# Transformer block: gated convolution, forget-gated attention and gated feed-forward, with RMS norms

A Trainium2 kernel in Tile, and a series of changes to it. Each change is traced through the code, then its result is given.

The kernel normalises eight row tiles of 128 rows, transposes them on the tensor engine, and projects them with weights split into a high and a low F32R part, so that a product is accumulated from `hh`, `lh` and `hl` passes. Strassen-style block products serve the large matrices, and intermediates such as `c_dram`, `qk_dram` and `ya_dram` pass through DRAM. Attention runs as 24 steps that overlap score, row maximum, transpose and `pv_pair` work, with the cumulative forget sums broadcast from `c_dram`. Tiles share slots by tag, and a slot is freed when all accesses of its tile are done. Tracked reads and writes order the engines, while `strict`, `pinned` and `ahead` set scheduling preferences around them.

## The inputs

The reference program's inputs, by name, type and shape:

~~~text
x: float32 [1, 1024, 1024]
norm_mix_pre: float32 [1, 1024]
norm_mix_post: float32 [1, 1024]
w_in: float32 [1, 1024, 5128]
b_f: float32 [1, 8]
conv_w: float32 [1, 3, 512]
w_branch: float32 [1, 2, 512, 1024]
w_out: float32 [1, 1024, 1024]
norm_ffn_pre: float32 [1, 1024]
norm_ffn_post: float32 [1, 1024]
w_gate_up: float32 [1, 1024, 5632]
w_down: float32 [1, 2816, 1024]
~~~

## The kernel

This version passes the check below. Parts that the changes do not touch are left out, as marked.

~~~python
from collections import defaultdict, deque
from contextlib import ExitStack
from types import SimpleNamespace
import concourse.bass as bass
import concourse.tile as tile
from concourse import mybir
from concourse.masks import make_identity, make_upper_triangular
from concourse._compat import with_exitstack
F32 = mybir.dt.float32
F32R = mybir.dt.float32r
AF = mybir.ActivationFunctionType
ALU = mybir.AluOpType
PSUM = bass.MemoryType.PSUM
DRAM = bass.MemoryType.DRAM
P = 128
S = 1024
D = 1024
KT = D // P
ST = S // P
NC = 512
H = 8
HD = 64
AW = 512
FH = 2816
NF = FH // P
NK = NF // 2
NG = (NK + 1) // 2
EPS = 1e-6
BIG = 1e30
C_Q, C_K, C_V = 0, 512, 1024
C_GB, C_GC, C_HC = 1544, 2056, 2568
C_GATE_C, C_GATE_A = 3080, 4104
VF = AW + H
HV = VF // 2
TAIL = 4
NPRE = 11
# ... lines 37 to 54 left out
):
# ... lines 56 to 59 left out
        def __init__(self, name):
            self.name, self.engine = name, getattr(bass_nc, name)
# ... lines 62 to 78 left out
    def pool(name, bufs=1, side="left", space=None):
        kw = dict(name=name, bufs=bufs)
        if space is not DRAM:
            kw["reuse_waits"] = "tile"
        if space is not None:
            kw["space"] = space
        else:
            kw["side"] = side
        stack = ExitStack()
        ctx.callback(stack.close)
        return stack.enter_context(tc.tile_pool(**kw)), stack.close
    def f32(ap):
        return ap.bitcast(F32)
    def add(o, a, b):
        nc.vector.tensor_tensor(o, a, b, op=ALU.add)
    def sub(o, a, b):
        nc.vector.tensor_tensor(o, a, b, op=ALU.subtract)
    def mul(o, a, b):
        nc.vector.tensor_tensor(o, a, b, op=ALU.mult)
    def pinned(call, *names):
        was, strict[0] = strict[0], names
        call()
        strict[0] = was
    def ahead(call, by=80):
        with tc.high_priority(offset=by):
            call()
    def copy(o, a):
        nc.scalar.activation(o, a, AF.Copy)
    def split(hi, lo, src):
        copy(hi, src)
        sub(lo, src, f32(hi))
# ... lines 110 to 117 left out
    stat.tile([P, 56], F32, name="pad", bufs=1)
    dpool, _ = pool("dram", space=DRAM)
    c_dram = dpool.tile([H, S], F32, name="c_dram")
    v_dram = dpool.tile([S, AW], F32, name="v_dram")
    x2_dram = dpool.tile([S, D], F32, name="x2_dram")
    qk_dram = [dpool.tile([2, P, S], F32, name=f"qk_dram{j}") for j in range(4)]
    ya_dram = [dpool.tile([P, S], F32, name=f"ya_dram{m}") for m in range(4)]
    a_dram = {
        o: [dpool.tile([2, P, NC], F32, name=f"a_dram{o}{g}") for g in range(NG)]
        for o in ("A11", "A12", "A22", "S1", "S2", "S3", "S4")
    }
    pre_dram = [dpool.tile([2, P, NC], F32, name=f"pre_dram{f}") for f in range(NPRE)]
    ri_dram = [dpool.tile([2, S], F32, name=f"ri_dram{j}") for j in range(4)]
    wo_dram = dpool.tile([4, 4, P, 2, NC], F32, name="wo_dram")
    sg_dram = [dpool.tile([2, P, S], F32, name=f"sg_dram{d}") for d in range(8)]
    cw = cpool.tile([P, 4, 4], F32, name="cw")[:, :3, :]
    bf = cpool.tile([P, 2 * H], F32, name="bf")[:, :H]
    ff = cpool.tile([P, ST, H], F32, name="ff")
    ident = cpool.tile([P, P], F32, name="ident")
    make_identity(bass_nc, ident)
    tri = cpool.tile([P, P], F32, name="tri")
    make_upper_triangular(bass_nc, tri)
    ones = cpool.tile([P, P], F32, name="ones")
    nc.vector.memset(ones, 1.0)
    mask = cpool.tile([P, P], F32, name="mask")
    def bcast_row(row, p, **kw):
        g = p.tile([P, row.shape[-1]], F32, **kw)
        nc.sync.dma_start(g, row.partition_broadcast(P))
        return g
    def st_tile(name, w=1):
        return stat.tile([P, w], F32, tag=name, name=name)
    def rms_scale(ssq, rest=None, tile_=st_tile, w=1):
        return rms_finish(*rms_root(ssq, rest, tile_, w), tile_, w)
    def rms_root(ssq, rest=None, tile_=st_tile, w=1):
        va, sq = (tile_(n, w) for n in ("va", "sq"))
        eps = -0.5 * EPS if rest is None else rest[1]
        nc.vector.tensor_scalar(va, ssq, -0.5 / D, eps, op0=ALU.mult, op1=ALU.add)
        if rest is None:
            nc.scalar.activation(sq, va, AF.Sqrt, scale=-2.0)
        else:
            nc.scalar.activation(sq, ssq, AF.Sqrt, scale=1.0 / D, bias=rest[0])
        return va, sq
    def rms_finish(va, sq, tile_=st_tile, w=1):
        r0 = tile_("r0", w)
        nc.vector.reciprocal(r0, sq)
        t0, r1 = (tile_(n, w) for n in ("t0", "r1"))
        if w == 1:
            nc.vector.scalar_tensor_tensor(t0, r0, va, r0, op0=ALU.mult, op1=ALU.mult)
        else:
            mul(t0, r0, va)
            mul(t0, t0, r0)
        nc.vector.scalar_tensor_tensor(r1, t0, 1.5, r0, op0=ALU.add, op1=ALU.mult)
        return r1
    zp, z_close = pool("z", side="right")
    def z_tile(name, dt=F32, w=S):
        return zp.tile([P, S], dt, tag="z", name=name, bufs=2)[:, :w]
    h_pool, h_close = pool("h1", side="right")
    def h_pair(name, shape):
        return [h_pool.tile(shape, F32R, name=f"{name}{t}") for t in "hl"]
# ... lines 177 to 183 left out
    ap.tile([P, 32], F32, name="pad")
# ... lines 185 to 187 left out
    def load_x(st):
        xt = ax.tile([P, D], F32, tag="x", name="xt", bufs=3)
        nc.sync.dma_start(xt, x2d[st * P : (st + 1) * P, :])
        return xt
    wrs = []
    def vf_tile(tag="vf", dt=F32):
        return ap.tile([P, VF + 8], dt, tag=tag, name=tag, bufs=6)[:, :VF]
    def wv_tile():
        k = len(wrs)
        wrs.append(
            ax.tile([P, VF], F32, tag="wr", name="wr", bufs=4) if k < 4 else vf_tile()
        )
    def load_wv(k):
        nc.sync.dma_start(wrs[k], win[k * P : (k + 1) * P, C_V : C_V + VF])
    strict[0] = engines
    ap.tile([P, D], F32, tag="hn", name="room", bufs=2)
# ... lines 204 to 206 left out
    gm = ax.tile([P, D], F32, name="gm")
# ... lines 208 to 220 left out
    wvh, wvl = (
        av.tile([P, KT, 2, HV + 12], F32R, name=n)[:, :, :, :HV] for n in ("wvh", "wvl")
    )
    spin = psa.tile([P, 4, P], F32, tag="mm", name="spin")
    for _ in range(33):
        nc.tensor.transpose(spin[:, 0, :], ident, ident)
    def split_wv(k, halves="hl"):
        wr = wrs[k].rearrange("p (n c) -> p n c", n=2)
        if "h" in halves:
            copy(wvh[:, k], wr)
        if "l" in halves:
            sub(wvl[:, k], wr, f32(wvh[:, k]))
    def norm_sum(st):
        xt = xq.popleft()
        hn = ap.tile([P, D], F32, tag="hn", name="hn", bufs=2)
        ssq = st_tile("ssq")
        nc.scalar.activation(hn, xt, AF.Square, accum_out=ssq)
        return xt, hn, ssq
    def norm_rest(st, xt, hn, rs):
        for c in (n1, n2) if st < 2 else (slice(0, D),):
            pinned(
                lambda: nc.vector.scalar_tensor_tensor(
                    hn[:, c], xt[:, c], rs, gm[:, c], op0=ALU.mult, op1=ALU.mult
                ),
                *(strict[0] or ("vector",)),
            )
        if st + 3 < ST:
            xq.append(load_x(st + 3))
        return hn
    def norm(st):
        xt, hn, ssq = norm_sum(st)
        return norm_rest(st, xt, hn, rms_scale(ssq))
    hraw = ah.tile([P, KT, NC], F32, name="hraw")
    def turned(hn, q):
        tp = psa.tile([P, 4, P], F32, tag="mm", name="tp")
        for k in range(4):
            kt = 4 * q + k
            nc.tensor.transpose(tp[:, k, :], hn[:, kt * P : (kt + 1) * P], ident)
        return tp
    def upper(st, tps):
        ss = slice(st * P, (st + 1) * P)
        ops = [tuple(t[:, :, ss] for t in b) for b in (hB11, hB21)]
        def rest():
            for q in range(2):
                copy(hraw[:, 4 * q : 4 * q + 4, ss], tps[q])
        return ops, rest
    def turn(st, hn):
        sl = st % 4
        ss = slice(sl * P, (sl + 1) * P)
        tps = [turned(hn, q) for q in range(2)]
        if st < 4:
            ops, rest = upper(st, tps)
            for op, tp in zip(ops, tps):
                split(*op, tp)
            return ops, rest
        b12, b12h, b12l = (
            vf_tile(dt=dt)[:, :NC].rearrange("p (a b) -> p a b", b=P) for dt in (F32, F32R, F32R)
        )
        split(b12h, b12l, tps[0])
        bot = [t[:, :, ss] for t in hB22]
        split(*bot, tps[1])
        copy(b12, tps[0])
        def rest():
            t12, t34 = (
                z_tile(n).rearrange("p (t k s) -> p t k s", t=2, k=4) for n in ("t12", "t34")
            )
            sub(t12[:, 0], b12, hraw[:, 0:4, ss])
            sub(t12[:, 1], tps[1], t12[:, 0])
            sub(t34[:, 0], tps[1], b12)
            sub(t34[:, 1], hraw[:, 4:8, ss], t12[:, 1])
            for o, t in ((hT12, t12), (hT34, t34)):
                pinned(lambda: split(*(x[:, :, :, ss] for x in o), t), "vector")
        return [(b12h, b12l), bot], rest
    def w0_tiles():
        return [
            w0.tile([P, KT, P], dt, tag=n, name=n, bufs=1)
            for n, dt in (("r0", F32), ("h0", F32R), ("l0", F32R))
        ]
    PASSES = dict(hh=(0, wvh), lh=(1, wvh), hl=(0, wvl))
    def v_bank():
        return psa.tile([P, 2, NC], F32, tag="pv", name="pv", bufs=2)
    def v_mm(pv, ops, k, which, start=False, stop=False):
        half, w = PASSES[which]
        for n in range(2):
            nc.tensor.matmul(
                pv[:, n, :HV], ops[k // 4][half][:, k % 4, :], w[:, k, n, :],
                start=start, stop=stop,
            )
    def v_out(st, pv):
        vs = av.tile([P, VF + 8], F32, tag="vs", name="vs", bufs=2)[:, :VF]
        copy(vs.rearrange("p (n c) -> p n c", n=2), pv[:, :, :HV])
        nc.gpsimd.dma_start(v_dram[st * P : (st + 1) * P, :], vs[:, :AW])
        return lambda: add(ff[:, st, :], vs[:, AW:VF], bf)
    def v_tile(st, ops, first=None):
        pv = v_bank()
        for k in range(KT):
            src = ops[k // 4]
            for n in range(2):
                mm3(
                    pv[:, n, :HV],
                    (src[0][:, k % 4, :], src[1][:, k % 4, :]),
                    (wvh[:, k, n, :], wvl[:, k, n, :]),
                    k == 0,
                    k == KT - 1,
                )
        if first is not None:
            first()
        v_out(st, pv)()
    def high(op, tp):
        copy(op[0], tp)
    def low(op, tp):
        sub(op[1], tp, f32(op[0]))
    def norm_halves():
        xt = xq.popleft()
        hn = ap.tile([P, D], F32, tag="hn", name="hn", bufs=2)
        sa, sb, rest, neg = (st_tile(n) for n in ("ssq", "nm", "nm", "nm"))
        nc.scalar.activation(hn[:, n1], xt[:, n1], AF.Square, accum_out=sa)
        nc.vector.tensor_tensor_reduce(
            hn[:, n2], xt[:, n2], xt[:, n2], 1.0, 0.0, op0=ALU.mult, op1=ALU.add,
            accum_out=sb,
        )
        nc.vector.tensor_scalar(rest, sb, 1.0 / D, EPS, op0=ALU.mult, op1=ALU.add)
        nc.vector.tensor_scalar(neg, sb, -0.5 / D, -0.5 * EPS, op0=ALU.mult, op1=ALU.add)
        return xt, hn, rms_scale(sa, (rest, neg))
    *one, rs0 = norm_halves()
    split_wv(0, "h")
    hn0 = norm_rest(0, *one, rs0)
    split_wv(0, "l")
    tp0 = [turned(hn0, q) for q in range(2)]
    op0, rest0 = upper(0, tp0)
    high(op0[0], tp0[0])
    low(op0[0], tp0[0])
    split_wv(1, "h")
    split_wv(1, "l")
    high(op0[1], tp0[1])
    one = norm_sum(1)
    nc.vector.tensor_copy(wvh[:, 2], wrs[2].rearrange("p (n c) -> p n c", n=2))
    root = rms_root(one[2])
    split_wv(3, "h")
    for k in range(4, KT):
        split_wv(k, "h")
    rs1 = rms_finish(*root)
    hn1 = norm_rest(1, *one[:2], rs1)
    pv0 = v_bank()
    def v0(k, which, **kw):
        v_mm(pv0, op0, k, which, **kw)
    low(op0[1], tp0[1])
    split_wv(2, "l")
    for k in range(2):
        v0(k, "hh", start=k == 0)
    v0(0, "hl")
    for k in range(2):
        v0(k, "lh")
    v0(1, "hl")
    for k in (2, 3):
        v0(k, "hh")
        v0(k, "lh")
    for k in (4, 5):
        v0(k, "hh")
    tp1 = [turned(hn1, q) for q in range(2)]
    for k in (4, 5):
        v0(k, "lh")
    for k in (6, 7):
        for which in ("hh", "lh"):
            v0(k, which)
    v0(2, "hl")
    op1, rest1 = upper(1, tp1)
    for k in (3, 4):
        split_wv(k, "l")
        v0(k, "hl")
    high(op1[0], tp1[0])
    low(op1[0], tp1[0])
    high(op1[1], tp1[1])
    split_wv(5, "l")
    low(op1[1], tp1[1])
    for k in (6, 7):
        split_wv(k, "l")
    pv1 = v_bank()
    def v1(k, which, **kw):
        v_mm(pv1, op1, k, which, **kw)
    for which in ("hh", "lh", "hl"):
        for k in range(4):
            v1(k, which, start=which == "hh" and k == 0)
    v0(5, "hl")
    for which in ("hh", "lh"):
        for k in range(4, KT):
            v1(k, which)
    rest0()
    hn = norm(2)
    three = norm_sum(3)
    three = norm_rest(3, *three[:2], rms_scale(three[2]))
    cur = turn(2, hn)
    for k in (6, 7):
        v0(k, "hl", stop=k == 7)
    ff0 = v_out(0, pv0)
    rest1()
    for k in range(4, KT):
        v1(k, "hl", stop=k == 7)
    hn = three
    ff1 = v_out(1, pv1)
    ff0()
    ff1()
    sub(mask, tri, ident)
    nc.vector.tensor_scalar(mask, mask, BIG, None, op0=ALU.mult)
    strict[0] = ("vector", "scalar")
    for st in range(2, ST):
        ops, rest = cur
        if st < 4:
            rest()
        if st + 1 < ST:
            cur = turn(st + 1, hn)
        if st + 2 < ST:
            hn = norm(st + 2)
        if st == 3:
            pinned(
                lambda: nc.sync.dma_start(cw, conv_w[0].rearrange("t (c p) -> p t c", p=P)),
                "sync",
            )
        if st + 3 == ST:
            ax_close()
            w0, w0_close = pool("w0", side="right")
            r0, h0, l0 = w0_tiles()
            nc.sync.dma_start(r0, win[:, C_Q : C_Q + P].rearrange("(k p) m -> p k m", p=P))
            split(h0, l0, r0)
        if st + 1 == ST:
            strict[0] = ("vector", "scalar")
        v_tile(st, ops, rest if st + 1 == ST else None)
        if 4 <= st < ST - 1:
            rest()
        if st > 2:
            strict[0] = ()
    ah_close()
    av_close()
# ... lines 454 to 456 left out
    def flat(t):
        return t.rearrange("p a b -> p (a b)")
    def kblk(t):
        return t.rearrange("p (a b) -> p a b", b=P)
    def wtile(tag, bufs, dt=F32, shape=(P, KT, P)):
        return wpool.tile(list(shape), dt, tag=tag, name=tag, bufs=bufs)
    def raw_t():
        return wtile("raw", 3)
    def hi_t():
        return wtile("hi", 4, F32R)
    def lo_t():
        return wtile("lo", 3, F32R)
    def s4_t():
        return wtile("s4", 1, F32, (P, 4, P))
    def s4h_t():
        return wtile("s4h", 2, F32R, (P, 4, P))
    def s4l_t():
        return wtile("s4l", 2, F32R, (P, 4, P))
    def kmaj(src):
        return src.rearrange("(k p) m -> p k m", p=P)
    LO, UP = slice(0, 4), slice(4, 8)
    def prep_first(src1, there=None):
        if there is None:
            r1 = raw_t()
            nc.sync.dma_start(r1, kmaj(src1))
            h1, l1 = hi_t(), lo_t()
            split(h1, l1, r1)
        else:
            r1, h1, l1 = there
        return dict(A11=(h1[:, LO], l1[:, LO]), A12=(h1[:, UP], l1[:, UP])), r1
    def prep_rest(src2, r1, behind=False):
        r2 = raw_t()
        nc.sync.dma_start(r2, kmaj(src2))
# ... lines 490 to 509 left out
    def prep_pair(src1, src2):
        w, r1 = prep_first(src1)
        return {**w, **prep_rest(src2, r1)}
    def prep_rest_alone(src1, src2):
        r1 = raw_t()
        nc.sync.dma_start(r1, kmaj(src1))
        return prep_rest(src2, r1, True)
    def bank(psp, name):
        return psp.tile([P, NC], F32, tag="mm", name=name)
    def prod(ps, w, b, first):
        (ah, al), (bh, bl) = w, b
        kw = {} if first else dict(skip_group_check=True)
        for k in range(4):
            mm3(
                ps,
                (ah[:, k, :], al[:, k, :]),
                (bh[:, k, :], bl[:, k, :]),
                first and k == 0,
                k == 3,
                **kw,
            )
    def t_(tmp, name):
        return tmp.tile([P, NC], F32, tag=name, name=name)
    def strassen_firsts(ws, hb, psp, tmp):
# ... lines 534 to 540 left out
        return list(zip(b1s, p1s))
    def strassen(w, hb, psp, tmp, p1=None, mid=None):
        b1 = None
        if p1 is None:
# ... lines 545 to 572 left out
        def more(self):
            if self.srcs and len(self.q) < 2:
                self.q.append(self.prep(*self.srcs.popleft()))
# ... lines 576 to 583 left out
    def wcols(c0):
        return win[:, c0 : c0 + P]
# ... lines 586 to 592 left out
    def forget_sums():
        tmp = s4_t().rearrange("p a b -> p (a b)").rearrange("p (n s h) -> n p s h", n=8, s=ST)
        names = ["na", "ea", "u1", "ln", "d1", "ru", "logf", "pre"]
        def ft(name):
            return tmp[names.index(name)]
        na = ft("na")
        nc.vector.scalar_tensor_tensor(na, ff, -1.0, ff, op0=ALU.mult, op1=ALU.min)
        ea = ft("ea")
        nc.scalar.activation(ea, na, AF.Exp)
        u1 = ft("u1")
        nc.vector.tensor_scalar(u1, ea, 1.0, None, op0=ALU.add)
        ln = ft("ln")
        nc.scalar.activation(ln, u1, AF.Ln)
        d1 = ft("d1")
        nc.vector.tensor_scalar(d1, u1, -1.0, None, op0=ALU.add)
        sub(d1, ea, d1)
        ru = ft("ru")
        nc.vector.reciprocal(ru, u1)
        mul(d1, d1, ru)
        add(ln, ln, d1)
        logf = ft("logf")
        nc.vector.scalar_tensor_tensor(logf, ff, 0.0, ln, op0=ALU.min, op1=ALU.subtract)
        pre = ft("pre")
        nc.gpsimd.memset(pre[:, 0, :], 0.0)
        for st in range(1, ST):
            add(pre[:, st, :], pre[:, st - 1, :], logf[:, st - 1, :])
        return logf, pre
    def forget_store(logf, pre):
        cps = bank(psm, "cps")[:, : ST * H].rearrange("p (s h) -> p s h", s=ST)
        nc.tensor.matmul(cps, tri, logf, start=True, stop=False)
        nc.tensor.matmul(cps, ones, pre, start=False, stop=True)
        cs_ = t0_.tile([P, H, ST], F32, name="cs_")
        copy(cs_, cps.rearrange("p s h -> p h s"))
        return cs_
    def forget_turn(cs_):
        ctp = bank(psm, "ctp")[:, :P]
        nc.tensor.transpose(ctp[: H * ST, :], cs_.rearrange("p h s -> p (h s)"), ident)
        cT = t0_.tile([H * ST, P], F32, name="cT")
        copy(cT, ctp[: H * ST, :])
        nc.gpsimd.dma_start(c_dram.rearrange("h (s p) -> (h s) p", p=P), cT)
    def cb_of(j, e, again=False):
        key = j, e, again
        if key not in cbs:
            p = t1 if j % 2 and not again else t0_
            cbs[key] = bcast_row(c_dram[2 * j + e], p, tag="cb", name="cb", bufs=2)
        return cbs[key]
    cbs, qks, stacks, vs_, rsums = {}, {}, {}, {}, {}
    def k_load(j):
        kl = flat(lo_t()) if j % 2 else z_tile("kl", F32R)
        nc.sync.dma_start(f32(kl), qk_dram[j][1])
        qks[j] = [None, kl]
    def q_load(j):
        qks[j][0] = flat(raw_t()) if j else z_tile("q0")
        nc.sync.dma_start(qks[j][0], qk_dram[j][0])
    def qk_tiles(j):
        stacks[j] = flat(hi_t()), flat(lo_t()), flat(hi_t()), qks[j][1]
# ... lines 649 to 659 left out
    def load_v(j):
        if j:
            t = t1.tile([P, ST, P], F32, tag="v", name="v", bufs=2)
# ... lines 663 to 668 left out
    def qk(j, i):
# ... lines 670 to 672 left out
        sps = [pss.tile([P, 2, NC], F32, tag="S", name="sp", bufs=2) for _ in range(1 + wide)]
# ... lines 674 to 690 left out
    def row_of(j, i, e):
        return cb_of(j, e, j == 3 and i > 3)
# ... lines 693 to 697 left out
    def p_tile(t, e):
        if (t, e) not in ps_:
            if t == 1:
                ps_[t, e] = flat(wtile("sx", 1) if e else raw_t())
            else:
                ps_[t, e] = (t1 if t % 2 else t0_).tile([P, S], F32, tag="p", name="pt", bufs=2)
        return ps_[t, e]
    def p_cols(t, i, e):
        o = sum(x + 1 for x in steps[t][1] if x > i) * P
        return p_tile(t, e)[:, o : o + (i + 1) * P]
    def row_max(t, i, e):
        j = steps[t][0]
        n = (i + 1) * P
        sp, b = sps[t, i][e]
        cb = row_of(j, i, e)
        pt, nm = p_cols(t, i, e), st_tile("nm")
        if n <= NC:
            args = pt, sp[:, b, :n], cb[:, :n]
        else:
            args = (
                pt.rearrange("p (b k) -> p b k", b=2),
                sp[:, :, : n // 2],
                cb[:, :n].rearrange("p (b k) -> p b k", b=2),
            )
        nc.vector.tensor_tensor_reduce(
            *args, 1.0, 3e38, op0=ALU.add, op1=ALU.min, accum_out=nm
        )
        nms[t, i, e] = nm
# ... lines 726 to 732 left out
    def turn_bank(t, e, half, engine):
        n = sum(i + 1 for i in steps[t][1])
        ks = range(4 * half, min(4 * half + 4, n))
        if not ks:
            return
        if (t, e) not in ptTs:
            ptTs[t, e] = (
                t1.tile([P, ST, P], F32, tag="pT", name="ptT", bufs=4)
                if t
                else raw_t()
            )
        tps = pss.tile([P, 4, P], F32, tag="T", name="tps", bufs=2)
        for k in ks:
            nc.tensor.transpose(
                tps[:, k - ks[0], :], ps_[t, e][:, k * P : (k + 1) * P], ident
            )
        o, a = ptTs[t, e][:, ks[0] : ks[-1] + 1, :], tps[:, : len(ks), :]
        def drain():
            if engine == "ACT":
                copy(o, a)
            else:
                nc.vector.tensor_copy(o, a)
        return drain
    steps = [(j, r) for j in range(3) for r in ((7,), (6,), (5,), (4,), (3, 2), (1, 0))]
    steps += [(3, r) for r in ((3, 2), (1, 0), (7,), (6,), (5,), (4,))]
    NU = len(steps)
    sps, nms, ps_, ptTs = {}, {}, {}, {}
    def step_qk(t):
        j, rows_ = steps[t]
        if j not in rsums:
            rsums[j] = t0_.tile([P, 4 * ST], F32, tag="rsum", name="rsum", bufs=2)[:, : 2 * ST]
        for i in rows_:
            sps[t, i] = qk(j, i)
    def last_pair(w):
        ma, mb = (pst.tile([P, NC], F32, tag=t, name=t) for t in ("ma", "mb"))
        def pr(ps, a, b, first):
            prod(ps, w[a], h1b[b], first)
# ... lines 770 to 834 left out
    def do(f, *args):
        return lambda: f(*args)
# ... lines 837 to 840 left out
    for ij, (kind, j, _, _) in enumerate(jobs):
        mid = None
        if ij in side:
            cut, store = side.pop(ij)
            mid = do(pinned, cut, "vector", "scalar")
        if ij == 2:
            logf_pre = forget_sums()
        if ij == 4:
            cs_ = forget_store(*logf_pre)
        if ij == 5:
            forget_turn(cs_)
        if ij < 2:
            if ij == 0:
                r1 = raw_t()
                nc.sync.dma_start(r1, kmaj(wcols(jobs[1][2])))
                t0_.tile([P, S], F32, tag="p", name="room", bufs=2)
                h1, l1 = (
                    kblk(t0_.tile([P, S], F32R, tag="cb", name=n, bufs=2)) for n in ("h1", "l1")
# ... lines 859 to 884 left out
        if kind == "qk":
            so = pp.tile([P, NC], F32, tag="so", name="so")
# ... lines 887 to 894 left out
        elif kind == "gb":
            for m, parts in ((j, (c11, c12)), (j + 1, (c21, c22))):
                zt = zts.pop(m)
                for n in range(2):
                    o = n * NC
                    ot = pp.tile([P, NC], F32, tag="so", name="ot")
# ... lines 901 to 903 left out
                    for t in (1, 0):
                        back = 2 - t
                        skip = 0 if n else back
                        nc.vector.scalar_tensor_tensor(
                            ot[:, skip:], zt[:, o + skip - back : o + NC - back],
                            cw[:, t, m : m + 1], ot[:, skip:],
                            op0=ALU.mult, op1=ALU.add,
                        )
                    yt = ot if parts[n] is c11 else parts[n]
                    mul(yt, ot, parts[n])
                    nc.gpsimd.dma_start(ya_dram[m][:, o : o + NC], yt)
        else:
            so = c11
            strict[0] = ()
            if ij < len(jobs) - 1:
                so = pp.tile([P, NC], F32, tag="so", name="so")
                nc.scalar.activation(so, c11, AF.Sigmoid)
                for t in (c12, c21, c22):
                    nc.scalar.activation(t, t, AF.Sigmoid)
            for r, c, t in ((0, n1, so), (0, n2, c12), (1, n1, c21), (1, n2, c22)):
# ... lines 924 to 932 left out
    um = um_pool.tile([P, KT, S], F32, name="um")
    yb_pool, yb_close = pool("yb", side="right")
    yb = yb_pool.tile([P, 4, S], F32, name="yb")
    tp_, tp_close = pool("att3")
    def halves_of(n):
        return [
            tp_.tile([P, 4, NC], F32R, tag=f"y{t}{n}", name=f"y{t}{n}", bufs=1) for t in "hl"
        ]
    ya2 = [halves_of(n) for n in range(2)]
    def sg_tile():
        return tp_.tile([P, NC], F32, tag="sg", name="sg", bufs=4)
# ... lines 944 to 953 left out
    def halve(hi, lo, src):
        copy(hi, src)
        return lambda: sub(lo, src, f32(hi))
    def split_ya(n, m):
        yh, yl = ya2[n]
        return halve(yh[:, m, :], yl[:, m, :], yas.pop((n, m)))
# ... lines 960 to 965 left out
    def load_sg(d):
        for n, ns in enumerate((n1, n2)):
            sgs[d, n] = sg_tile()
            nc.sync.dma_start(sgs[d, n], sg_dram[d][0][:, ns])
# ... lines 970 to 973 left out
    def branch_a(d, n, psp, tag):
        ns = (n1, n2)[n]
        ps = psp.tile([P, NC], F32, tag=tag, name="pba")
# ... lines 977 to 983 left out
    FILL = [(d, n) for n in range(2) for d in range(2)]
    FILL += [(d, n) for d in range(2, 6) for n in range(2)] + [(6, 0)]
    def filler():
        for d, n in FILL:
            yield from branch_a(d, n, pst, "mb")
    invs, rbs = {}, {}
    def inverse(j):
        invs[j] = st_tile("ri", 2 * ST)
        nc.vector.reciprocal(invs[j], rsums[j])
    def inverse_rows(j, psp, tag, bufs=1):
        tr = psp.tile([P, 4, P], F32, tag=tag, name="tr", bufs=bufs)[: 2 * ST, 0, :]
        nc.tensor.transpose(tr, invs[j], ident)
        def drain():
            rT = t1.tile([2 * ST, P], F32, tag="rT", name="rT", bufs=2)
            nc.vector.tensor_copy(rT, tr)
            for e in range(2):
                nc.sync.dma_start(
                    ri_dram[j][e].rearrange("(i p) -> i p", p=P), rT[e * ST : (e + 1) * ST, :]
                )
            rb = rbs[j] = tp_.tile([P, S], F32, tag="rb", name="rb", bufs=1)
            for e in range(2):
                nc.sync.dma_start(
                    rb[e * HD : (e + 1) * HD, :], ri_dram[j][e].partition_broadcast(HD)
                )
        return drain
    po = [None]
    def pv_pair(t):
        j, rows_ = steps[t]
        k0 = 0
        for i in rows_:
            if i % 4 == 3:
                po[0] = pst.tile([P, 4, P], F32, tag="ma", name="po")
            for k in range(i + 1):
                for e in range(2):
                    nc.tensor.matmul(
                        po[0][e * HD : (e + 1) * HD, i % 4, :],
                        vs_[j][:, k, e * HD : (e + 1) * HD],
                        ptTs[t, e][:, k0 + k, :],
                        start=(k == 0),
                        stop=(k == i),
                    )
            k0 += i + 1
            if i % 4 == 0:
                copy(
                    yb[:, j, i * P : (i + 4) * P].rearrange("p (a b) -> p a b", a=4),
                    po[0],
                )
    def divide(j, n):
        ns = (n1, n2)[n]
        mul(yb[:, j, ns], yb[:, j, ns], rbs[j][:, ns])
    fill = filler()
    units = {7: 2, 8: 2, 9: 4, 10: 4, 11: 4}
    units |= {12: 3, 13: 1, 14: 2, 15: 2, 16: 4, 17: 4}
    units |= {18: 2, 19: 2, 20: 3, 21: 1, 22: 2, 23: 2, 24: 4, 25: 4}
    wbr = {}
    wbh, wbl = [], []
    def load_kv(j):
        cb_of(j, 0)
        cb_of(j, 1)
        k_load(j)
        load_v(j)
    def load_wb(k):
        wbr[k] = flat(wtile("sx", 1) if k == 3 else raw_t())
        nc.sync.dma_start(wbr[k], w_branch[0, 1][k * P : (k + 1) * P, :])
# ... lines 1048 to 1058 left out
        (6, 0, 0), (6, 0, 1), (7, 0, 2), (7, 0, 3), (8, 1, 0), (9, 1, 1), (9, 1, 2), (9, 1, 3),
    ):
        cuts[t].append(do(split_ya, n, m))
    for d, t in enumerate((6, 8, 11, 13, 17, 20, 23, 25)):
        cuts[t].append(do(split_wa, d))
    for k, t in enumerate((20, 22, 24, 25)):
        cuts[t].append(do(split_wb, k))
    at[2].append(do(q_load, 1))
    for t, j in ((7, 2), (13, 3)):
        at[t] += [do(load_kv, j), do(q_load, j)]
    for t, n, m in ((2, 0, 0), (3, 0, 2), (3, 1, 0), (6, 1, 2)):
        at[t].append(do(load_ya, n, m))
    for d, t in enumerate((2, 6, 8, 11, 13, 17, 20, 23)):
        at[t].append(do(load_wa, d))
    for d, t in enumerate((3, 6, 10, 11, 15, 17, 21, 24)):
        at[t].append(do(load_sg, d))
    at[18] += [do(cb_of, 3, 0, True), do(cb_of, 3, 1, True)]
    for k in range(4):
        at[19].append(do(load_wb, k))
    rows = {9: 0, 14: 1, 20: 2}
    for t, j in rows.items():
        at[t - 1].append(do(inverse, j))
        for n in range(2):
            at[t + 2 + n].append(do(divide, j, n))
    load_kv(1)
    for t in range(2, NU + 2):
        turned = None
        now = groups(t) if t < NU else ([], [])
        back = t - 1 if t <= NU else None
        wide = back and sum(i + 1 for i in steps[back][1]) > 6
        if t < NU:
            step_qk(t)
        if t > 6:
            pv_pair(t - 2)
        if t in rows:
            turned = inverse_rows(rows[t], pst, "mb")
        if t == NU + 1:
            turned = inverse_rows(3, pss, "T", 2)
        if back:
            da = turn_bank(back, 0, 0, "ACT")
            db = turn_bank(back, 0, 1, "DVE")
            da()
        if t <= 6:
            pv_pair(t - 2)
        for i, e in now[0]:
            row_max(t, i, e)
        if t < NU and len(steps[t][1]) > 1:
# ... lines 1106 to 1161 left out
    def x_tile(n, p=None):
        return (p or wx).tile([P, 2, 4, NC], F32R, tag=f"x{n}", name=f"x{n}", bufs=1)
    def both(t):
        return t[:, 0], t[:, 1]
    wo = [None] * 7
    def load_wo(o, k):
        nc.sync.dma_start(f32(wo[o][:, :, k, :]), wo_dram[o - T1, k])
# ... lines 1169 to 1176 left out
    PAIRS = ST // 2
    firsts, s3 = [None] * PAIRS, [None] * PAIRS
    def blocks(i):
        a, b = (slice(t * P, (t + 1) * P) for t in (2 * i, 2 * i + 1))
        return um[:, LO, a], um[:, UP, a], um[:, LO, b], um[:, UP, b]
# ... lines 1182 to 1191 left out
    def minus(i, o, a, b, op=ALU.subtract):
        e = nc.vector if i else nc.gpsimd
        e.tensor_tensor(o, a, b, op=op)
    def sums(i, t):
        a11, a12, a21, a22 = blocks(i)
        s3[i] = t
# ... lines 1198 to 1201 left out
    for n in range(2):
        ns = slice(n * NC, (n + 1) * NC)
        for d in range(KT):
# ... lines 1205 to 1213 left out
            ps = psm.tile([P, NC], F32, tag="mm", name="pbb")
# ... lines 1215 to 1241 left out
    def st2(name, bufs=2):
        return ep.tile([P, 2], F32, tag=name, name=name, bufs=bufs)
    def scale2(ssq):
        return rms_scale(ssq, None, lambda n, w: st2(n), 2)
    def square(src, acc):
        junk = ep.tile([P, NC], F32, tag="junk", name="junk")
        nc.scalar.activation(junk, src, AF.Square, accum_out=acc)
    sx = wtile("sx", 1)
    for i in range(1, PAIRS):
        first_ops(i, hi_t(), lo_t())
        sums(i, ep.tile([P, 4, P], F32, name="s3") if i == 3 else sx[:, 4 * i - 4 : 4 * i])
    def load_xt(st):
        xt = ep.tile([P, D], F32, name="xt") if st % 3 == 2 else z_tile("xt")
# ... lines 1255 to 1261 left out
    def first(i):
        b1s[i] = pk.tile([P, NC], F32, tag="p1", name="p1")
        prod(b1s[i], firsts[i]["A11"], wob[B11], True)
        t = raw_t() if i < 3 else ep.tile([P, KT, P], F32, name="keep")
        keeps.append(flat(t))
        copy(keeps[i][:, n2], b1s[i])
# ... lines 1268 to 1287 left out
    def p_s2(i):
        prod(b1s[i], rests[i]["S2"], wob[T2], False)
        copy(keeps[i][:, n2], b1s[i])
    def p_s1(i):
        b3s[i] = bank(psm, "b3")
        prod(b3s[i], rests[i]["S1"], wob[T1], True)
    def p_s3(i):
        prod(b1s[i], rests[i]["S3"], wob[T3], False)
        c22s[i] = t_(fe, "c22")
        def keep():
            copy(c22s[i], b1s[i])
            add(c22s[i], c22s[i], b3s[i])
        ahead(keep)
        square(c22s[i], qbs[i][:, 1:2])
    def p_s4(i):
        prod(b3s[i], rests[i]["S4"], wob[B22], False)
        add(keeps[i][:, n2], keeps[i][:, n2], b3s[i])
        square(keeps[i][:, n2], qbs[i][:, 0:1])
    def p_a22(i):
        prod(b1s[i], rests[i]["A22"], wob[T4], False)
        square(b1s[i], qas[i][:, 1:2])
    def e_norm(i):
        qa = qas[i]
        add(qa, qa, qbs[i])
        rs = scale2(qa)
        tt = keeps[i], ep.tile([P, D], F32, tag="t", name="tt", bufs=1)
# ... lines 1314 to 1334 left out
    def e_turn(i):
        for e in range(2):
            st = 2 * i + e
            ss = slice(st * P, (st + 1) * P)
            for q in range(2):
                tp = psm.tile([P, 4, P], F32, tag="mm", name="tp")
                def turns():
                    for k in range(4):
                        kt = 4 * q + k
                        nc.tensor.transpose(
                            tp[:, k, :], turned[i][e][:, kt * P : (kt + 1) * P], ident
                        )
                pinned(turns, "tensor")
                ahead(lambda: copy(um[:, 4 * q : 4 * q + 4, ss], tp))
    for step in (0, 1, 2, 3):
        first(step)
        if step:
            second(step - 1)
    second(PAIRS - 1)
    wo[B22] = x_tile(0)
    wob[B22] = both(wo[B22])
    for k in (0, 2):
        w = ep.tile([P, D], F32, tag="t", name="wr", bufs=1)
        cut_wo(w, ((B22, 4 + k, n2), (B22, 5 + k, n2)))
    def f_src(f):
        return wgu[:, f * P : (f + 1) * P], wgu[:, FH + f * P : FH + (f + 1) * P]
    FIRSTS = [*range(2, NPRE), 0, 1]
    begun, kept = {}, {}
    def f_begin(n, b1, p1):
        f = FIRSTS[n]
        w, _ = prep_first(f_src(f)[0])
        prod(b1, w["A11"], hb[B11], True)
        pinned(lambda: copy(p1, b1), *(("scalar",) if n >= 8 else ()))
        if f > 1:
            nc.gpsimd.dma_start(pre_dram[f][0], p1)
        begun[n] = w, b1, p1
    def f_end(n, c11):
        f = FIRSTS[n]
        w, b1, p1 = begun.pop(n)
        prod(b1, w["A12"], hb[B21], False)
        copy(c11, b1)
        if f > 1:
            nc.gpsimd.dma_start(pre_dram[f][1], c11)
# ... lines 1378 to 1381 left out
    def half_split(b, i):
        ss = slice(2 * i * P, (2 * i + 2) * P)
        split(hb[b][0][:, :, ss], hb[b][1][:, :, ss], um[:, (LO, UP)[b], ss])
# ... lines 1385 to 1421 left out
    def begin_early(f):
        if f == 2:
            raw_t()
        f_begin(f, pk.tile([P, NC], F32, tag="p1", name="b1"), early[f])
    def end_early(f):
        f_end(f, flat(s4_t()))
# ... lines 1428 to 1444 left out
    hch = hc_pool.tile([P, 4, NC], F32R, name="hch")
    hcl = hc_pool.tile([P, 4, NC], F32R, name="hcl")
    hb[B22] = hch, hcl
    def first_tile(n, name, slot):
        f = FIRSTS[n]
        return um[:, slot, (n1, n2)[f]] if f < 2 else t_(fp, name)
    for n in range(4, NPRE + 1):
        if n < NPRE:
            f_begin(n, bank(psm, "b1"), first_tile(n, "c21", 7))
        if n > 4:
            f_end(n - 1, first_tile(n - 1, "c12", 6))
        if n < 8:
            h2_sums(n - 4)
        if n == 8:
            for sl in range(4):
                a = slice(sl * P, (sl + 1) * P)
                b = slice(NC + sl * P, NC + (sl + 1) * P)
                pinned(lambda: split(hch[:, :, a], hcl[:, :, a], um[:, UP, b]), "scalar")
    wd = wdn.rearrange("(k h p) d -> h p k d", h=2, p=P)
    def pairs_of(t):
        return flat(t).rearrange("p (a b) -> p a b", a=2)
    def y_slot(f):
        return um[:, 4 * (f // 2 % 2) + f % 2, :]
    def y_sums(k):
        y1, y2 = y_slot(2 * k), y_slot(2 * k + 1)
        u = um[:, 4 * (k % 2) + 2 : 4 * (k % 2) + 4, :].rearrange("p a (b c) -> p (a b) c", b=2)
        ops = dict(A11=y1[:, n1], A12=y2[:, n1], A22=y2[:, n2])
        ops |= {f"S{n + 1}": u[:, n] for n in range(4)}
# ... lines 1473 to 1517 left out
    gfo = gp.tile([P, D], F32, name="gfo")
    tl = [gp.tile([P, 2, NC], F32, name=f"tl{g}") for g in range(NG)]
    gp.tile([P, D], F32, tag="x2", name="room", bufs=4)
    gp.tile([P, 2, NC], F32, tag="graw", name="room", bufs=4)
    tk = [gp.tile([P, 2, NC], F32, name=f"tk{g}") for g in range(NG)]
    count = {"raw": 0, "ops": 1}
    SETS = TAIL
    def cut(t, g):
        return t[:, : min(2, NK - 2 * g)]
    def g_tile(tag, bufs, dt=F32):
        return gp.tile([P, 2, NC], dt, tag=tag, name=tag, bufs=bufs)
# ... lines 1529 to 1561 left out
            def then():
                load_w(1, n2, g, l)
                sub(k, l, k)
            return k, then
        if o == "B22":
            def then():
                load_w(0, n1, g, l)
                sub(l, k, l)
# ... lines 1570 to 1596 left out
    def banks():
        return [bank(psm, "pd") for _ in range(4)]
# ... lines 1599 to 1624 left out
    def quarter(slot):
        return [um[:, slot + sl // 2, (sl % 2) * NC : (sl % 2 + 1) * NC] for sl in range(4)]
    p1, c22, c11, c12 = (quarter(s_) for s_ in (4, 6, 0, 2))
    def wide(name, w=4):
        return gp.tile([P, w], F32, name=name)
    sums = {n: wide(f"sum_{n}") for n in ("c11", "c12", "c22", "c21", "both", "rest", "neg")}
    wide("pad", 72)
    def sq_scale(o, c, key, sl):
        junk = gp.tile([P, NC], F32, tag="junk", name="junk", bufs=2)
        nc.scalar.activation(junk, c, AF.Square, accum_out=sums[key][:, sl : sl + 1])
        mul(o, c, gfo[:, n1 if key in ("c11", "c21") else n2])
    def load_x2(tile_):
        xt = gp.tile([P, D], F32, tag="x2", name="x2t", bufs=4)
        nc.sync.dma_start(xt, x2_dram[tile_ * P : (tile_ + 1) * P, :])
        return xt
    def finish(tile_, xt, rs, parts):
        for ns, c in parts:
            nc.vector.scalar_tensor_tensor(c, c, rs, xt[:, ns], op0=ALU.mult, op1=ALU.add)
            nc.sync.dma_start(o2d[tile_ * P : (tile_ + 1) * P, ns], c)
    rs0, xts0 = [], []
    def rows_0(sl):
        if sl == 0:
            for t in range(4):
                xts0.append(load_x2(t))
                sq_scale(c12[t], c12[t], "c12", t)
            add(sums["both"], sums["c11"], sums["c12"])
            rs0.append(rms_scale(sums["both"], None, wide, 4))
        finish(sl, xts0[sl], rs0[0][:, sl : sl + 1], ((n1, c11[sl]), (n2, c12[sl])))
    xts1 = []
    def rows_1(sl):
        xts1.append(load_x2(4 + sl))
        sq_scale(c22[sl], c22[sl], "c22", sl)
        if sl == 3:
            for n, f in (("rest", 1.0), ("neg", -0.5)):
                nc.vector.tensor_scalar(
                    sums[n], sums["c22"], f / D, f * EPS, op0=ALU.mult, op1=ALU.add
                )
    def last(sl):
        sq_scale(p1[sl], xb[sl], "c21", sl)
        one = slice(sl, sl + 1)
        rs = rms_scale(sums["c21"][:, one], [sums[n][:, one] for n in ("rest", "neg")])
        finish(4 + sl, xts1[sl], rs, ((n2, c22[sl]), (n1, p1[sl])))
    def to(dst, how, *src):
        return lambda sl: how(dst[sl], *(t[sl] for t in src))
    pinned(lambda: ready.extend(prep_down(*jobs_d.popleft()) for _ in range(2)), "sync")
    xb = banks()
    product(xb, True, to(p1, copy, xb))
    nc.sync.dma_start(gfo, norm_ffn_post[0].partition_broadcast(P))
    yb_ = banks()
    product(yb_, True, to(c11, add, p1, yb_))
# ... lines 1675 to 1687 left out
_INS = [
# ... lines 1689 to 1691 left out
_OUTS = [((1, S, D), "float32")]
def kernel(**inputs):
# ... lines 1694 to 1702 left out
    for name in _INS:
        a = _np.ascontiguousarray(inputs[name])
        arrays[f"in_{name}_dram"] = a
        args.append(
            nc.dram_tensor(
# ... lines 1708 to 1710 left out
    for i, (shape, dtype) in enumerate(_OUTS):
        dt = _mybir.dt.from_np(_np.dtype(dtype))
        args.append(nc.dram_tensor(f"out_{i}_dram", shape, dt, kind="ExternalOutput").ap())
# ... lines 1714 to 1718 left out
~~~

## The check

Each version is built for the chip and then run in the instruction-level simulator with its race detector on. The run must end, and the outputs must be finite and agree with the reference within bounds. A version can fail by a data race (a PSUM bank conflict among them), a semaphore race, a deadlock, NaN or inf, wrong values, a read of memory that it has not written, or a refusal by the build. The simulator fills memory that was never written with NaN and refuses most reads of bytes that still belong to an earlier tile. Tile gives a tile its slot at its first write; tiles of one tag take their slots in the order in which the code first writes them, while other ready work may be reordered; a deadlock over slots is found when the kernel is built.

## Change 1, to the kernel above

~~~diff
--- before.py
+++ after.py
@@ -238,11 +238,8 @@
         return xt, hn, ssq
     def norm_rest(st, xt, hn, rs):
         for c in (n1, n2) if st < 2 else (slice(0, D),):
-            pinned(
-                lambda: nc.vector.scalar_tensor_tensor(
-                    hn[:, c], xt[:, c], rs, gm[:, c], op0=ALU.mult, op1=ALU.mult
-                ),
-                *(strict[0] or ("vector",)),
+            nc.vector.scalar_tensor_tensor(
+                hn[:, c], xt[:, c], rs, gm[:, c], op0=ALU.mult, op1=ALU.mult
             )
         if st + 3 < ST:
             xq.append(load_x(st + 3))
@@ -288,8 +285,8 @@
             sub(t12[:, 1], tps[1], t12[:, 0])
             sub(t34[:, 0], tps[1], b12)
             sub(t34[:, 1], hraw[:, 4:8, ss], t12[:, 1])
-            for o, t in ((hT12, t12), (hT34, t34)):
-                pinned(lambda: split(*(x[:, :, :, ss] for x in o), t), "vector")
+            split(*(t[:, :, :, ss] for t in hT12), t12)
+            split(*(t[:, :, :, ss] for t in hT34), t34)
         return [(b12h, b12l), bot], rest
     def w0_tiles():
         return [
@@ -352,11 +349,11 @@
     low(op0[0], tp0[0])
     split_wv(1, "h")
     split_wv(1, "l")
-    high(op0[1], tp0[1])
     one = norm_sum(1)
     nc.vector.tensor_copy(wvh[:, 2], wrs[2].rearrange("p (n c) -> p n c", n=2))
     root = rms_root(one[2])
     split_wv(3, "h")
+    high(op0[1], tp0[1])
     for k in range(4, KT):
         split_wv(k, "h")
     rs1 = rms_finish(*root)
@@ -375,12 +372,10 @@
     for k in (2, 3):
         v0(k, "hh")
         v0(k, "lh")
-    for k in (4, 5):
-        v0(k, "hh")
+    v0(4, "hh")
     tp1 = [turned(hn1, q) for q in range(2)]
-    for k in (4, 5):
-        v0(k, "lh")
-    for k in (6, 7):
+    v0(4, "lh")
+    for k in (5, 6, 7):
         for which in ("hh", "lh"):
             v0(k, which)
     v0(2, "hl")
@@ -846,9 +841,7 @@
         if ij == 2:
             logf_pre = forget_sums()
         if ij == 4:
-            cs_ = forget_store(*logf_pre)
-        if ij == 5:
-            forget_turn(cs_)
+            forget_store(*logf_pre)
         if ij < 2:
             if ij == 0:
                 r1 = raw_t()
@@ -909,9 +902,8 @@
                             cw[:, t, m : m + 1], ot[:, skip:],
                             op0=ALU.mult, op1=ALU.add,
                         )
-                    yt = ot if parts[n] is c11 else parts[n]
-                    mul(yt, ot, parts[n])
-                    nc.gpsimd.dma_start(ya_dram[m][:, o : o + NC], yt)
+                    mul(ot, ot, parts[n])
+                    nc.gpsimd.dma_start(ya_dram[m][:, o : o + NC], ot)
         else:
             so = c11
             strict[0] = ()
@@ -1294,10 +1286,8 @@
     def p_s3(i):
         prod(b1s[i], rests[i]["S3"], wob[T3], False)
         c22s[i] = t_(fe, "c22")
-        def keep():
-            copy(c22s[i], b1s[i])
-            add(c22s[i], c22s[i], b3s[i])
-        ahead(keep)
+        copy(c22s[i], b1s[i])
+        add(c22s[i], c22s[i], b3s[i])
         square(c22s[i], qbs[i][:, 1:2])
     def p_s4(i):
         prod(b3s[i], rests[i]["S4"], wob[B22], False)
~~~

The change drops several engine pins and one priority hint, moves `high(op0[1], tp0[1])` and some `v0` matmuls, multiplies into `ot` in every `gb` case, and calls `forget_store` without a later `forget_turn`. Two things are to be checked: whether `c_dram` is written before `cb_of` broadcasts its rows, and whether `ot` keeps its `so` slot until the DMA into `ya_dram` has read it.

`cb_of` fills its tile through `bcast_row(c_dram[2 * j + e], ...)`, a DMA that spreads one row of 1024 floats over 128 partitions. The printed writer of `c_dram` is the last line of `forget_turn`, which stores `cT`. The diff deletes `forget_turn(cs_)` under `if ij == 5:`, its one printed call. `forget_store` still copies the sums into the SBUF tile `cs_`, but its return value is dropped, so nothing transposes or stores them. `load_kv(1)` still calls `cb_of(j, 0)` and `cb_of(j, 1)`. With no earlier write there is nothing for these reads to wait on.

In the `gb` case `mul(ot, ot, parts[n])` reads and writes the same 512 columns, and the DMA into `ya_dram` then reads `ot`. That DMA is an access of `ot`, so its `so` slot stays taken until the read is done. This place holds.

The break is at `c_dram`: all 8 rows are memory never written, filled with NaN, and the broadcasts read them before `row_max` can add them. On a chip, too, those rows would not hold the forget sums.

Verdict: it produces NaN or inf.

Result: the version produced NaN or inf.

~~~text
NonfiniteError: c_dram_64 has 131072 nan elements, 100%
~~~

## Change 2, to the kernel above

~~~diff
--- before.py
+++ after.py
@@ -238,11 +238,8 @@
         return xt, hn, ssq
     def norm_rest(st, xt, hn, rs):
         for c in (n1, n2) if st < 2 else (slice(0, D),):
-            pinned(
-                lambda: nc.vector.scalar_tensor_tensor(
-                    hn[:, c], xt[:, c], rs, gm[:, c], op0=ALU.mult, op1=ALU.mult
-                ),
-                *(strict[0] or ("vector",)),
+            nc.vector.scalar_tensor_tensor(
+                hn[:, c], xt[:, c], rs, gm[:, c], op0=ALU.mult, op1=ALU.mult
             )
         if st + 3 < ST:
             xq.append(load_x(st + 3))
@@ -288,8 +285,8 @@
             sub(t12[:, 1], tps[1], t12[:, 0])
             sub(t34[:, 0], tps[1], b12)
             sub(t34[:, 1], hraw[:, 4:8, ss], t12[:, 1])
-            for o, t in ((hT12, t12), (hT34, t34)):
-                pinned(lambda: split(*(x[:, :, :, ss] for x in o), t), "vector")
+            split(*(t[:, :, :, ss] for t in hT12), t12)
+            split(*(t[:, :, :, ss] for t in hT34), t34)
         return [(b12h, b12l), bot], rest
     def w0_tiles():
         return [
@@ -352,11 +349,11 @@
     low(op0[0], tp0[0])
     split_wv(1, "h")
     split_wv(1, "l")
-    high(op0[1], tp0[1])
     one = norm_sum(1)
     nc.vector.tensor_copy(wvh[:, 2], wrs[2].rearrange("p (n c) -> p n c", n=2))
     root = rms_root(one[2])
     split_wv(3, "h")
+    high(op0[1], tp0[1])
     for k in range(4, KT):
         split_wv(k, "h")
     rs1 = rms_finish(*root)
@@ -375,12 +372,10 @@
     for k in (2, 3):
         v0(k, "hh")
         v0(k, "lh")
-    for k in (4, 5):
-        v0(k, "hh")
+    v0(4, "hh")
     tp1 = [turned(hn1, q) for q in range(2)]
-    for k in (4, 5):
-        v0(k, "lh")
-    for k in (6, 7):
+    v0(4, "lh")
+    for k in (5, 6, 7):
         for which in ("hh", "lh"):
             v0(k, which)
     v0(2, "hl")
@@ -1345,7 +1340,7 @@
                             tp[:, k, :], turned[i][e][:, kt * P : (kt + 1) * P], ident
                         )
                 pinned(turns, "tensor")
-                ahead(lambda: copy(um[:, 4 * q : 4 * q + 4, ss], tp))
+                copy(um[:, 4 * q : 4 * q + 4, ss], tp)
     for step in (0, 1, 2, 3):
         first(step)
         if step:
@@ -1364,7 +1359,7 @@
         f = FIRSTS[n]
         w, _ = prep_first(f_src(f)[0])
         prod(b1, w["A11"], hb[B11], True)
-        pinned(lambda: copy(p1, b1), *(("scalar",) if n >= 8 else ()))
+        copy(p1, b1)
         if f > 1:
             nc.gpsimd.dma_start(pre_dram[f][0], p1)
         begun[n] = w, b1, p1
@@ -1459,7 +1454,7 @@
             for sl in range(4):
                 a = slice(sl * P, (sl + 1) * P)
                 b = slice(NC + sl * P, NC + (sl + 1) * P)
-                pinned(lambda: split(hch[:, :, a], hcl[:, :, a], um[:, UP, b]), "scalar")
+                split(hch[:, :, a], hcl[:, :, a], um[:, UP, b])
     wd = wdn.rearrange("(k h p) d -> h p k d", h=2, p=P)
     def pairs_of(t):
         return flat(t).rearrange("p (a b) -> p a b", a=2)
~~~

The change drops engine pins from norms, splits and copies, drops the priority hint in `e_turn`, and moves `high(op0[1], tp0[1])` and some `v0` matmuls. Two things are to be checked: whether both halves of `op0[1]` are written before the `v0` matmuls that read them, and whether the split into `hch` and `hcl` reads `um[:, UP, b]` before `f_begin` overwrites slot 7.

`v_mm` picks `ops[k // 4]`, so it reads `op0[1]` only for `k` of 4 to 7, first in `v0(4, "hh")`. `high(op0[1], tp0[1])` now stands after `split_wv(3, "h")`, and `low(op0[1], tp0[1])` stands before the first `v0` of all. `low` subtracts `f32(op[0])`, so it waits on `high`. Both halves precede every reader. The moved products keep their number: 8 each of `hh`, `lh` and `hl`, with `v0(0, "hh")` still the starting one.

The split at `n == 8` reads slots 4 to 7 of `um`, columns 512 to 1023, in four pieces of 128. `FIRSTS` holds 2 to 10 at `n` of 0 to 8, then 0 and 1. So `first_tile(n, "c21", 7)` returns part of `um` only at `n` of 9, columns 0 to 511, and at `n` of 10, columns 512 to 1023. Slot 6 is written by `f_end` where the loop's `n` is 10 and 11. All these writes stand after the split and touch tracked bytes, so the overlapping ones wait for its copy and subtraction without any pin.

Verdict: it passes the check.

Result: the version passed the check.

## Change 3, to the kernel above

~~~diff
--- before.py
+++ after.py
@@ -330,32 +330,22 @@
         copy(op[0], tp)
     def low(op, tp):
         sub(op[1], tp, f32(op[0]))
-    def norm_halves():
-        xt = xq.popleft()
-        hn = ap.tile([P, D], F32, tag="hn", name="hn", bufs=2)
-        sa, sb, rest, neg = (st_tile(n) for n in ("ssq", "nm", "nm", "nm"))
-        nc.scalar.activation(hn[:, n1], xt[:, n1], AF.Square, accum_out=sa)
-        nc.vector.tensor_tensor_reduce(
-            hn[:, n2], xt[:, n2], xt[:, n2], 1.0, 0.0, op0=ALU.mult, op1=ALU.add,
-            accum_out=sb,
-        )
-        nc.vector.tensor_scalar(rest, sb, 1.0 / D, EPS, op0=ALU.mult, op1=ALU.add)
-        nc.vector.tensor_scalar(neg, sb, -0.5 / D, -0.5 * EPS, op0=ALU.mult, op1=ALU.add)
-        return xt, hn, rms_scale(sa, (rest, neg))
-    *one, rs0 = norm_halves()
-    split_wv(0, "h")
-    hn0 = norm_rest(0, *one, rs0)
+    one = norm_sum(0)
+    rs0 = rms_scale(one[2])
+    for k in range(3):
+        split_wv(k, "h")
+    hn0 = norm_rest(0, *one[:2], rs0)
     split_wv(0, "l")
     tp0 = [turned(hn0, q) for q in range(2)]
     op0, rest0 = upper(0, tp0)
     high(op0[0], tp0[0])
     low(op0[0], tp0[0])
-    split_wv(1, "h")
+    high(op0[1], tp0[1])
     split_wv(1, "l")
-    high(op0[1], tp0[1])
+    split_wv(2, "l")
     one = norm_sum(1)
-    nc.vector.tensor_copy(wvh[:, 2], wrs[2].rearrange("p (n c) -> p n c", n=2))
     root = rms_root(one[2])
+    low(op0[1], tp0[1])
     split_wv(3, "h")
     for k in range(4, KT):
         split_wv(k, "h")
@@ -364,26 +354,20 @@
     pv0 = v_bank()
     def v0(k, which, **kw):
         v_mm(pv0, op0, k, which, **kw)
-    low(op0[1], tp0[1])
-    split_wv(2, "l")
-    for k in range(2):
+    for k in range(3):
         v0(k, "hh", start=k == 0)
     v0(0, "hl")
-    for k in range(2):
+    for k in range(3):
         v0(k, "lh")
     v0(1, "hl")
-    for k in (2, 3):
+    for k in (3, 4, 5, 6):
         v0(k, "hh")
         v0(k, "lh")
-    for k in (4, 5):
-        v0(k, "hh")
+        if k == 3:
+            v0(2, "hl")
     tp1 = [turned(hn1, q) for q in range(2)]
-    for k in (4, 5):
-        v0(k, "lh")
-    for k in (6, 7):
-        for which in ("hh", "lh"):
-            v0(k, which)
-    v0(2, "hl")
+    for which in ("hh", "lh"):
+        v0(7, which)
     op1, rest1 = upper(1, tp1)
     for k in (3, 4):
         split_wv(k, "l")
~~~

The change replaces `norm_halves` by `norm_sum`, makes `wvh` pieces 1 and 2 earlier, and reorders the `op0` splits and the `v0` matmuls around `tp1`. Two things are to be checked: whether each `v0` product is issued once, after its `op0`, `wvh` and `wvl` pieces are written and after the starting one, and whether `tp0` frees its `mm` slots without waiting on `tp1`.

`PASSES` names three products for each of eight `k`. The new head issues `hh` and `lh` for 0 to 2, then for 3 to 6, then for 7 after `tp1`; `hl` comes for 0, 1 and 2 here, and for 3 to 7 in the lines that follow. That is 24 products, each once. `v0(0, "hh")` is first and alone carries `start`, for its two `pv0` halves, each in its own bank. All `wvh` pieces, `wvl` pieces 0 to 2 and both halves of `op0[0]` and `op0[1]` are written above `pv0 = v_bank()`. Pieces 3 to 7 of `wvl` are each split before their `hl`.

The readers of `tp0` are the four `high` and `low` calls, all above `tp1 = [turned(hn1, q) for q in range(2)]`, and the two copies of `rest0`. Those copies read `tps[q]` and write columns 0 to 127 of `hraw`; no operand comes from `tp1`. `rest0()` keeps its place after the splits of `tp1`, as in the passing version, and the diff asks for no further `mm` tile.

`norm_sum(0)` accumulates all 1024 squares, and `scale=-2.0` on `va` gives the root of `ssq / D + EPS`, so `rs0` is the full scale.

Verdict: it passes the check.

Result: the version passed the check.
